# Finer semaphores and earlier issue for the sample memory-cache loads, and the first pre-norm chunk moved forward in the Activation engine's turn between matmul blocks

A Trainium2 kernel in raw Bass, reviewed for correctness before it was run.

## The reference

~~~python
import math
import jax, jax.numpy as jnp
from jax import lax
import numpy as np
D_MODEL = 1024
BATCH = 1
SEQ = 512
DEPTH = 2
DEC_BATCH = 8
DEC_SEQ = 8
PAST_LEN = 1024
PAGE_SIZE = 128
N_A = DEPTH // 2
N_B = DEPTH - N_A
DN_HEADS = 6
DN_DK = 128
DN_DV = 128
DN_CONV = 4
DN_CHUNK = 64
DN_QKV = DN_HEADS * (2 * DN_DK + DN_DV)
DN_WIDTH = DN_HEADS * DN_DV
SB_HEADS = 12
SB_DH = 64
SB_WIDTH = SB_HEADS * SB_DH
SB_BIAS_INIT = -9.0
Q_BLOCK = 128
N_MEM = 256
MEM_HEADS = 4
MEM_DH = 64
MEM_WIDTH = MEM_HEADS * MEM_DH
D_FF = 2816
FFN_CONV = 3
EPS = 1e-6
A_DN_COLS = DN_QKV + DN_WIDTH + 2 * DN_HEADS
A_IN_COLS = A_DN_COLS + MEM_WIDTH
A_MIX = DN_WIDTH + MEM_WIDTH
B_IN_COLS = SB_WIDTH + MEM_WIDTH
B_MIX = SB_WIDTH + MEM_WIDTH
kernel_name = "yoco_deltanet_stickbreaking_decoder_step"
def rms_norm(x, gain):
    xf = x.astype(jnp.float32)
    y = xf * lax.rsqrt(jnp.mean(xf * xf, axis=-1, keepdims=True) + EPS)
    return (y * gain.astype(jnp.float32)).astype(x.dtype)
def l2_normalize(x):
    xf = x.astype(jnp.float32)
    return xf * lax.rsqrt(jnp.sum(xf * xf, axis=-1, keepdims=True) + EPS)
def causal_conv(x, state, w, b=None):
    width, t = w.shape[0], x.shape[1]
    xp = jnp.concatenate([state.astype(x.dtype), x], axis=1)
    y = xp[:, 0:t] * w[0]
    for i in range(1, width):
        y = y + xp[:, i:i + t] * w[i]
    if b is not None:
        y = y + b
    return y, xp[:, xp.shape[1] - (width - 1):]
def gated_delta_rule(q, k, v, beta, g, s0):
    bsz, t, nh, dk = q.shape
    dv = v.shape[-1]
    c = min(DN_CHUNK, t)
    n = -(-t // c)
    pad = n * c - t
    def prep(a):
        a = jnp.pad(a, [(0, 0), (0, pad)] + [(0, 0)] * (a.ndim - 2))
        a = a.reshape((bsz, n, c) + a.shape[2:])
        return jnp.moveaxis(a, 3, 1)
    q, k, v, beta, g = (prep(a) for a in (q * dk ** -0.5, k, v, beta, g))
    gc = jnp.cumsum(g, axis=-1)
    idx = jnp.arange(c)
    tril = idx[:, None] >= idx[None, :]
    strict = idx[:, None] > idx[None, :]
    gamma = jnp.exp(jnp.where(tril, gc[..., :, None] - gc[..., None, :], -jnp.inf))
    kb = k * beta[..., None]
    low = jnp.where(strict, jnp.einsum('bhncd,bhnsd->bhncs', kb, k) * gamma, 0.0)
    rhs = jnp.concatenate([v * beta[..., None], kb * jnp.exp(gc)[..., None]], axis=-1)
    sol = lax.linalg.triangular_solve(jnp.eye(c, dtype=low.dtype) + low, rhs,
                                      left_side=True, lower=True)
    u, w = sol[..., :dv], sol[..., dv:]
    attn = jnp.einsum('bhncd,bhnsd->bhncs', q, k) * gamma
    q_dec = q * jnp.exp(gc)[..., None]
    g_last = gc[..., -1]
    k_dec = k * jnp.exp(g_last[..., None] - gc)[..., None]
    def step(s, xs):
        u_c, w_c, attn_c, qd_c, kd_c, gl_c = xs
        v_new = u_c - jnp.einsum('bhcd,bhde->bhce', w_c, s)
        o = jnp.einsum('bhcd,bhde->bhce', qd_c, s) + jnp.einsum('bhcs,bhse->bhce', attn_c, v_new)
        s = s * jnp.exp(gl_c)[..., None, None] + jnp.einsum('bhcd,bhce->bhde', kd_c, v_new)
        return s, o
    xs = tuple(jnp.moveaxis(a, 2, 0) for a in (u, w, attn, q_dec, k_dec, g_last))
    s_final, o = lax.scan(step, s0, xs)
    o = jnp.transpose(o, (1, 0, 3, 2, 4)).reshape(bsz, n * c, nh, dv)[:, :t]
    return o, s_final
def deltanet_mixer(proj, conv_state, s0, conv_w, a_log, dt_bias, o_gain):
    bsz, t = proj.shape[:2]
    qkv, conv_new = causal_conv(proj[..., :DN_QKV], conv_state, conv_w)
    qkv = jax.nn.silu(qkv)
    hk = DN_HEADS * DN_DK
    q = l2_normalize(qkv[..., :hk].reshape(bsz, t, DN_HEADS, DN_DK))
    k = l2_normalize(qkv[..., hk:2 * hk].reshape(bsz, t, DN_HEADS, DN_DK))
    v = qkv[..., 2 * hk:].reshape(bsz, t, DN_HEADS, DN_DV).astype(jnp.float32)
    z = proj[..., DN_QKV:DN_QKV + DN_WIDTH].reshape(bsz, t, DN_HEADS, DN_DV).astype(jnp.float32)
    b_in = proj[..., DN_QKV + DN_WIDTH:DN_QKV + DN_WIDTH + DN_HEADS].astype(jnp.float32)
    a_in = proj[..., DN_QKV + DN_WIDTH + DN_HEADS:A_DN_COLS].astype(jnp.float32)
    beta = jax.nn.sigmoid(b_in)
    g = -jnp.exp(a_log.astype(jnp.float32)) * jax.nn.softplus(a_in + dt_bias.astype(jnp.float32))
    o, s_new = gated_delta_rule(q, k, v, beta, g, s0.astype(jnp.float32))
    o = rms_norm(o, o_gain) * jax.nn.silu(z)
    return o.reshape(bsz, t, DN_WIDTH).astype(proj.dtype), conv_new, s_new.astype(s0.dtype)
def memory_kv(mem, mem_norm, w_mem_kv):
    mn = rms_norm(mem[None], mem_norm[:, None, None, :])
    kv = jnp.einsum('lbmd,lde->lbme', mn, w_mem_kv)
    shp = kv.shape[:3] + (MEM_HEADS, MEM_DH)
    return kv[..., :MEM_WIDTH].reshape(shp), kv[..., MEM_WIDTH:].reshape(shp)
def memory_attend(q, mk, mv):
    bsz, t = q.shape[:2]
    qh = q.reshape(bsz, t, MEM_HEADS, MEM_DH)
    s = jnp.einsum('bthd,bmhd->bhtm', qh, mk).astype(jnp.float32) * (MEM_DH ** -0.5)
    p = jax.nn.softmax(s, axis=-1).astype(mv.dtype)
    return jnp.einsum('bhtm,bmhd->bthd', p, mv).reshape(bsz, t, MEM_WIDTH)
def conv_ffn(x, state, w_up, conv_w, conv_b, w_down):
    h, state_new = causal_conv(x @ w_up, state, conv_w, conv_b)
    y = jax.nn.gelu(h[..., :D_FF], approximate=True) * h[..., D_FF:]
    return y @ w_down, state_new
def stick_breaking_block(q, k, v, bias, q_pos, k_pos):
    z = jnp.einsum('bqhd,bkhd->bhqk', q, k).astype(jnp.float32) * (SB_DH ** -0.5)
    z = z + bias.astype(jnp.float32)[None, :, None, None]
    mask = k_pos[None, :] < q_pos[:, None]
    log_keep = jnp.where(mask, jax.nn.log_sigmoid(-z), 0.0)
    incl = lax.cumsum(log_keep, axis=3, reverse=True)
    excl = jnp.concatenate([incl[..., 1:], jnp.zeros_like(incl[..., :1])], axis=-1)
    wts = jnp.where(mask, jnp.exp(jax.nn.log_sigmoid(z) + excl), 0.0)
    return jnp.einsum('bhqk,bkhd->bqhd', wts.astype(v.dtype), v)
def stick_breaking(q, k, v, bias, q_pos, k_pos):
    bsz, tq = q.shape[:2]
    qb = min(Q_BLOCK, tq)
    n = -(-tq // qb)
    pad = n * qb - tq
    qp = jnp.pad(q, ((0, 0), (0, pad), (0, 0), (0, 0))).reshape(bsz, n, qb, SB_HEADS, SB_DH)
    qp = jnp.transpose(qp, (1, 0, 2, 3, 4))
    pp = jnp.pad(q_pos, (0, pad)).reshape(n, qb)
    out = lax.map(lambda a: stick_breaking_block(a[0], k, v, bias, a[1], k_pos), (qp, pp))
    return jnp.transpose(out, (1, 0, 2, 3, 4)).reshape(bsz, n * qb, SB_HEADS, SB_DH)[:, :tq]
def run_trunk(x, q_pos, mem_k, mem_v, dn_conv0, dn_s0, ffn_conv0, k_past, v_past, k_pos_past,
              norm_mix_pre, norm_mix_post, norm_ffn_pre, norm_ffn_post,
              w_in_a, w_out_a, dn_conv_w, dn_a_log, dn_dt_bias, dn_o_gain,
              kv_norm, w_kv, w_in_b, w_out_b, sb_bias,
              ffn_w_up, ffn_conv_w, ffn_conv_b, ffn_w_down):
    bsz, t = x.shape[:2]
    h = x
    dn_s_new, dn_conv_new, ffn_conv_new = [], [], []
    k_new = v_new = k_all = v_all = k_pos = None
    for l in range(DEPTH):
        xn = rms_norm(h, norm_mix_pre[l])
        if l < N_A:
            proj = xn @ w_in_a[l]
            dn_out, c_new, s_new = deltanet_mixer(proj[..., :A_DN_COLS], dn_conv0[l], dn_s0[l],
                                                  dn_conv_w[l], dn_a_log[l], dn_dt_bias[l], dn_o_gain[l])
            dn_conv_new.append(c_new)
            dn_s_new.append(s_new)
            mem_out = memory_attend(proj[..., A_DN_COLS:], mem_k[l], mem_v[l])
            mix = jnp.concatenate([dn_out, mem_out], axis=-1) @ w_out_a[l]
        else:
            j = l - N_A
            proj = xn @ w_in_b[j]
            q = proj[..., :SB_WIDTH].reshape(bsz, t, SB_HEADS, SB_DH)
            sb_out = stick_breaking(q, k_all, v_all, sb_bias[j], q_pos, k_pos).reshape(bsz, t, SB_WIDTH)
            mem_out = memory_attend(proj[..., SB_WIDTH:], mem_k[l], mem_v[l])
            mix = jnp.concatenate([sb_out, mem_out], axis=-1) @ w_out_b[j]
        h = h + rms_norm(mix, norm_mix_post[l])
        f, fc_new = conv_ffn(rms_norm(h, norm_ffn_pre[l]), ffn_conv0[l], ffn_w_up[l],
                             ffn_conv_w[l], ffn_conv_b[l], ffn_w_down[l])
        ffn_conv_new.append(fc_new)
        h = h + rms_norm(f, norm_ffn_post[l])
        if l == N_A - 1:
            kv = rms_norm(h, kv_norm) @ w_kv
            k_new = kv[..., :SB_WIDTH].reshape(bsz, t, SB_HEADS, SB_DH)
            v_new = kv[..., SB_WIDTH:].reshape(bsz, t, SB_HEADS, SB_DH)
            k_all = jnp.concatenate([k_past.astype(k_new.dtype), k_new], axis=1)
            v_all = jnp.concatenate([v_past.astype(v_new.dtype), v_new], axis=1)
            k_pos = jnp.concatenate([k_pos_past, q_pos])
    return (h, jnp.stack(dn_s_new), jnp.stack(dn_conv_new), jnp.stack(ffn_conv_new), k_new, v_new)
def setup_inputs(seed: int = 0) -> dict:
    key = jax.random.key(seed)
    ks = iter(jax.random.split(key, 48))
    f32 = jnp.float32
    def nrm(shape, scale=1.0):
        return jax.random.normal(next(ks), shape, f32) * scale
    def gain(shape):
        return 1.0 + nrm(shape, 0.02)
    n_pages = PAST_LEN // PAGE_SIZE
    n_used = DEC_BATCH * n_pages
    n_phys = n_used + max(1, n_used // 4)
    page_table = jax.random.permutation(next(ks), n_phys)[:n_used].reshape(DEC_BATCH, n_pages).astype(jnp.int32)
    dt = jnp.exp(jax.random.uniform(next(ks), (N_A, DN_HEADS), f32,
                                    minval=math.log(1e-3), maxval=math.log(1e-1)))
    return {
        "x_prompt": nrm((BATCH, SEQ, D_MODEL)),
        "x_sample": nrm((DEC_BATCH, DEC_SEQ, D_MODEL)),
        "mem_prompt": nrm((BATCH, N_MEM, D_MODEL)),
        "cache_k": nrm((n_phys, PAGE_SIZE, SB_HEADS, SB_DH)),
        "cache_v": nrm((n_phys, PAGE_SIZE, SB_HEADS, SB_DH)),
        "page_table": page_table,
        "cache_mem_k": nrm((DEPTH, DEC_BATCH, N_MEM, MEM_HEADS, MEM_DH)),
        "cache_mem_v": nrm((DEPTH, DEC_BATCH, N_MEM, MEM_HEADS, MEM_DH)),
        "state_dn": nrm((N_A, DEC_BATCH, DN_HEADS, DN_DK, DN_DV), 0.1),
        "state_dn_conv": nrm((N_A, DEC_BATCH, DN_CONV - 1, DN_QKV)),
        "state_ffn_conv": nrm((DEPTH, DEC_BATCH, FFN_CONV - 1, 2 * D_FF)),
        "norm_mix_pre": gain((DEPTH, D_MODEL)),
        "norm_mix_post": gain((DEPTH, D_MODEL)),
        "norm_ffn_pre": gain((DEPTH, D_MODEL)),
        "norm_ffn_post": gain((DEPTH, D_MODEL)),
        "w_in_a": nrm((N_A, D_MODEL, A_IN_COLS), D_MODEL ** -0.5),
        "w_out_a": nrm((N_A, A_MIX, D_MODEL), A_MIX ** -0.5),
        "dn_conv_w": nrm((N_A, DN_CONV, DN_QKV), DN_CONV ** -0.5),
        "dn_a_log": jnp.log(jax.random.uniform(next(ks), (N_A, DN_HEADS), f32, minval=1.0, maxval=16.0)),
        "dn_dt_bias": dt + jnp.log(-jnp.expm1(-dt)),
        "dn_o_gain": gain((N_A, DN_DV)),
        "kv_norm": gain((D_MODEL,)),
        "w_kv": nrm((D_MODEL, 2 * SB_WIDTH), D_MODEL ** -0.5),
        "w_in_b": nrm((N_B, D_MODEL, B_IN_COLS), D_MODEL ** -0.5),
        "w_out_b": nrm((N_B, B_MIX, D_MODEL), B_MIX ** -0.5),
        "sb_bias": SB_BIAS_INIT + nrm((N_B, SB_HEADS), 0.5),
        "mem_norm": gain((DEPTH, D_MODEL)),
        "w_mem_kv": nrm((DEPTH, D_MODEL, 2 * MEM_WIDTH), D_MODEL ** -0.5),
        "ffn_w_up": nrm((DEPTH, D_MODEL, 2 * D_FF), D_MODEL ** -0.5),
        "ffn_conv_w": nrm((DEPTH, FFN_CONV, 2 * D_FF), FFN_CONV ** -0.5),
        "ffn_conv_b": nrm((DEPTH, 2 * D_FF), 0.01),
        "ffn_w_down": nrm((DEPTH, D_FF, D_MODEL), D_FF ** -0.5),
    }
def reference(x_prompt, x_sample, mem_prompt, cache_k, cache_v, page_table, cache_mem_k, cache_mem_v,
              state_dn, state_dn_conv, state_ffn_conv,
              norm_mix_pre, norm_mix_post, norm_ffn_pre, norm_ffn_post,
              w_in_a, w_out_a, dn_conv_w, dn_a_log, dn_dt_bias, dn_o_gain,
              kv_norm, w_kv, w_in_b, w_out_b, sb_bias, mem_norm, w_mem_kv,
              ffn_w_up, ffn_conv_w, ffn_conv_b, ffn_w_down):
    weights = (norm_mix_pre, norm_mix_post, norm_ffn_pre, norm_ffn_post,
               w_in_a, w_out_a, dn_conv_w, dn_a_log, dn_dt_bias, dn_o_gain,
               kv_norm, w_kv, w_in_b, w_out_b, sb_bias,
               ffn_w_up, ffn_conv_w, ffn_conv_b, ffn_w_down)
    bp, tp = x_prompt.shape[:2]
    dtp = x_prompt.dtype
    mem_k_p, mem_v_p = memory_kv(mem_prompt, mem_norm, w_mem_kv)
    y_prompt, dn_s_p, dn_c_p, ffn_c_p, k_p, v_p = run_trunk(
        x_prompt, jnp.arange(tp, dtype=jnp.int32), mem_k_p, mem_v_p,
        jnp.zeros((N_A, bp, DN_CONV - 1, DN_QKV), dtp),
        jnp.zeros((N_A, bp, DN_HEADS, DN_DK, DN_DV), dtp),
        jnp.zeros((DEPTH, bp, FFN_CONV - 1, 2 * D_FF), dtp),
        jnp.zeros((bp, 0, SB_HEADS, SB_DH), dtp), jnp.zeros((bp, 0, SB_HEADS, SB_DH), dtp),
        jnp.zeros((0,), jnp.int32), *weights)
    bs, ts = x_sample.shape[:2]
    past_len = page_table.shape[1] * cache_k.shape[1]
    k_past = cache_k[page_table].reshape(bs, past_len, SB_HEADS, SB_DH)
    v_past = cache_v[page_table].reshape(bs, past_len, SB_HEADS, SB_DH)
    y_sample, dn_s_s, dn_c_s, ffn_c_s, k_s, v_s = run_trunk(
        x_sample, past_len + jnp.arange(ts, dtype=jnp.int32), cache_mem_k, cache_mem_v,
        state_dn_conv, state_dn, state_ffn_conv,
        k_past, v_past, jnp.arange(past_len, dtype=jnp.int32), *weights)
    return (y_prompt, y_sample, dn_s_p, dn_c_p, ffn_c_p, k_p, v_p, mem_k_p, mem_v_p,
            dn_s_s, dn_c_s, ffn_c_s, k_s, v_s)
_drawn_inputs = setup_inputs
def setup_inputs(seed=0):
    import zlib
    import numpy as np
    out = dict(_drawn_inputs(seed))
    spreads = {}
    factors = {'norm_ffn_post': 3.559,
     'dn_o_gain': 3.332,
     'kv_norm': 2.726,
     'mem_norm': 2.902,
     'ffn_conv_b': 5.122}
    for name, (base, spread) in spreads.items():
        noise = np.random.default_rng([zlib.crc32(name.encode()), seed]).standard_normal(out[name].shape)
        drawn = base * np.exp(spread * noise) if base else spread * noise
        out[name] = __import__('jax').numpy.asarray(drawn.astype(out[name].dtype))
    for name, factor in factors.items():
        out[name] = (out[name] * factor).astype(out[name].dtype)
    return out
~~~

## The kernel before

This version passed the check below.

Parts that the change does not touch are left out, as marked.

~~~python
from contextlib import ExitStack
import numpy as np
import concourse.bass as bass
from concourse import mybir
from concourse.alu_op_type import AluOpType as ALU
ACT = mybir.ActivationFunctionType
F32 = mybir.dt.float32
F32R = mybir.dt.float32r
I32 = mybir.dt.int32
AX_X = mybir.AxisListType.X
P = 128
D_MODEL = 1024
KD = D_MODEL // P
SEQ = 512
DEC_B, DEC_T = 8, 8
NS = DEC_B * DEC_T
NT = SEQ + NS
HALF = NT // 2
DN_H = 6
QKV = 3 * DN_H
DN_TAPS, FF_TAPS = 4, 3
FF = 2816 // P
SB_H, DH = 12, 64
SBC = SB_H * DH // P
MEMC = 2
N_MEM = 256
PAGES = 8
NC = PAGES + 1
QC = 2 * DEC_T
ZW = PAGES * P + NS
SLOT = KD * P
THIRDS = [KD, KD, FF - 2 * KD]
NEG = -1.0e30
EPS = 1e-6
EXP_LN = "natural_log_exp_and_others"
SILU, GELU = "silu_and_others", "gelu_apprx_tanh_and_others"
NCH = SEQ // P
KVR = SBC * NT + NCH * SBC * P + SBC * P
ARENA = (QKV + DN_H + 2 * KD) * NT + KVR
CH = ARENA // NT
LEVELS = 7
LEVELS_S = 3
# ... lines 43 to 58 left out
SETS = 6
# ... lines 60 to 78 left out
UNIT_PLAN = [("in_a", QKV + DN_H + MEMC), ("out_a", KD), ("up0", 2 * FF), ("down0", 3 * KD), ("k", SBC), ("v", SBC),
             ("in_b", SBC + MEMC), ("out_b", KD), ("up1", 2 * FF), ("down1", 3 * KD), ("mem0", 4), ("mem1", 4)]
UNITS = dict(UNIT_PLAN)
PLAIN = ("mem0", "mem1")
XSPLIT = [("in_a", KD), ("out_a", KD), ("up0", 2 * KD), ("down0", FF), ("k", 2 * KD), ("in_b", KD), ("out_b", KD), ("up1", 2 * KD),
# ... lines 84 to 99 left out
GAINS = ["mem0", "mem1", "mix_pre0", "mix_post0", "ffn_pre0", "ffn_post0", "kv", "mix_pre1", "mix_post1",
         "ffn_pre1", "ffn_post1"]
def build(nc, d):
    with ExitStack() as ctx:
        def sb(name, *shape, dt=F32):
            return ctx.enter_context(nc.sbuf_tensor(name, list(shape), dt))
        def sem(name):
            return ctx.enter_context(nc.semaphore(name))
        PB = ctx.enter_context(nc.psum_tensor("PB", [P, 8, 512], F32))
# ... lines 109 to 111 left out
        BIG, MIX, XN = (QKV + DN_H), (QKV + DN_H) + KD, (QKV + DN_H) + 2 * KD
# ... lines 113 to 149 left out
        CSB = P + SEQ + SETS * NS + 2 * SB_H
        sq = allv[:, BIG - 2:BIG, :]
        A, R = slice(0, KD), slice(MIX, XN)
        M, U, Z = slice(BIG, MIX), slice(KD, 2 * KD), slice(2 * KD, BIG)
        PLACE = {"in_a": (Z, R, M), "out_a": (M, R, M), "k": (U, R, M), "in_b": (A, Z, A), "out_b": (M, R, M)}
# ... lines 155 to 157 left out
        AHEAD = 6
        hi_row = [0, 1, *range(18, FF), *range(2, 18)]
        parts = {(p.start, p.stop): nc.alloc_sbuf_tensor_at(f"parts{p.start}_{p.stop}", [P, p.stop - p.start, NT], F32R,
                                                            offset=at + 4 * NT * p.start)
                 for p in (A, R, M, Z, slice(0, FF), slice(FF, 2 * FF))}
        PLACE["v"] = PLACE["k"]
        PLACE = {n: (allv[:, x, :], parts[h.start, h.stop], parts[lo.start, lo.stop]) for n, (x, h, lo) in PLACE.items()}
        outv = allv[:, A, :]
        downv = allv[:, 2 * FF:2 * FF + KD, :]
        epsc, alog, dtb, ogain = small[:, 0:1], small[:, 1:7], small[:, 7:13], small[:, 13:14]
        nalog = small[:, 14:20]
        onec = small[:, 32:33]
        o = KVR - (2 * (SEQ + 3) + 2 * DEC_B * 11 + 3 * NT)
        rawp = kvr[:, o:o + 2 * (SEQ + 3)].rearrange("p (a n) -> p a n", a=2)
        o += 2 * (SEQ + 3)
        raws = kvr[:, o:o + 2 * DEC_B * 11].rearrange("p (a b n) -> p a b n", a=2, b=DEC_B)
        o += 2 * DEC_B * 11
        acc = kvr[:, o:o + 2 * NT].rearrange("p (a n) -> p a n", a=2)
        o += 2 * NT
        gate = kvr[:, o:o + NT]
        kvT = kvr[:, 0:SBC * NT].rearrange("p (c n) -> p c n", c=SBC)
        o = SBC * NT
        vtok = kvr[:, o:o + NCH * SBC * P].rearrange("p (t n) -> p t n", t=NCH)
        o += NCH * SBC * P
        vnew64 = kvr[:, o:o + SBC * P]
        w_full = [sem("w_full0"), sem("w_full1")]
        hi_ready, lo_ready, xhi, xlo = (sem(n) for n in ("hi_ready", "lo_ready", "xhi", "xlo"))
        unit_done, evacuated = sem("unit_done"), sem("evacuated")
        mem_loaded, loaded, consts_b = sem("mem_loaded"), sem("loaded"), sem("consts_b")
        first_in, x_in = sem("first_in"), [sem(f"x_in{c}") for c in range(KD)]
        mem_w, mem_scaled = [sem(f"mem_w{x}") for x in range(4)], sem("mem_scaled")
        mem_done, mem_out, z_gated = sem("mem_done"), sem("mem_out"), sem("z_gated")
        sq_ready, sq_summed, rstd_ready, normed = sem("sq_ready"), sem("sq_summed"), sem("rstd_ready"), sem("normed")
        post_sq, post_added, post_summed, scaled = sem("post_sq"), sem("post_added"), sem("post_summed"), sem("scaled")
        tapped = sem("tapped")
        dve_own, act_own, pool_own = sem("dve_own"), sem("act_own"), sem("pool_own")
        conv_done, tail_kept, gated = sem("conv_done"), sem("tail_kept"), sem("gated")
        y_ready, pads_ready, pads_zeroed = sem("y_ready"), sem("pads_ready"), sem("pads_zeroed")
        stored = sem("stored")
        state_in = sem("state_in")
        zeroed = sem("zeroed")
        tk_pe, tk_act, tk_dve = sem("tk_pe"), sem("tk_act"), sem("tk_dve")
        v_turned, v_read = sem("v_turned"), sem("v_read")
        kv_stored, mkv_stored, queries = sem("kv_stored"), sem("mkv_stored"), sem("queries")
        mem_in = [sem("mem_in0"), sem("mem_in1")]
        hid = sem("hid")
        ba_done, ba_out = sem("ba_done"), sem("ba_out")
        ba_rows = rstd[0:2 * DN_H, :]
        half_done, half_out = sem("half_done"), sem("half_out")
        n_stored = [0]
        def store(eng, out, src):
            eng.dma_start(out, src).then_inc(stored, 16)
            n_stored[0] += 16
        class Own:
            def __init__(self, s):
                self.sem, self.value = s, 0
            def inc(self):
                self.value += 1
                return 1
        dv, ac, po = Own(dve_own), Own(act_own), Own(pool_own)
        norm_no = [0]
        NORMS = ["mix_pre0", "mem", "mix_post0", "ffn_pre0", "ffn_post0", "kv", "mix_post1", "ffn_pre1", "ffn_post1"]
        RSTDS = [1 if n in ("mix_pre0", "mem") else 2 for n in NORMS]
        stat = {n: sum(RSTDS[:i + 1]) for i, n in enumerate(NORMS)}
        SQUARES = [0 if "post" in n else KD * r for n, r in zip(NORMS, RSTDS)]
        POSTS = [n for n in NORMS if "post" in n]
        EARLY = [2 if n.startswith("mix") else 1 for n in POSTS]
        early = {n: sum(EARLY[:i]) for i, n in enumerate(POSTS)}
        PART = [slice(b * HALF, (b + 1) * HALF) for b in range(2)]
        squares = {n: sum(SQUARES[:i]) for i, n in enumerate(NORMS)}
        xflat = xnT[:, :, :].rearrange("p c n -> p (c n)")
        HW = DN_H * P
        def tile6(i):
            if i < 6:
                a = xflat[:, i * HW:(i + 1) * HW]
            else:
                a = kvr[:, (i - 6) * HW:(i - 5) * HW]
            return a.rearrange("p (h n) -> p h n", h=DN_H)
        (qn, kn, eg, ktk, vb, wk, gamT, LT, Tm, TT, M1, BT, WTn, qdec, Sst) = (tile6(i) for i in range(15))
        sqq, sqk, rq, rk = Tm, TT, M1, BT
        bigv = big[:, :].rearrange("p (c n) -> p c n", n=NT)
        ug, ib = vb, wk
        vst = WTn
        vnew, osq, ro = BT, M1, Tm
        S8 = [bigv[:, 8 * x:8 * x + 8, c * P:(c + 1) * P] for c in range(3) for x in range(2)]
        qw = qdec.rearrange("p h (x b t) -> p h b x t", x=2, b=DEC_B)
        mask4 = small[0:NS, 44:48]
        vmask = [a[0:NS, :, :].rearrange("p h n -> p (h n)")[:, 0:512].rearrange("p (b n) -> p b n", b=4)
                 for a in (LT, WTn, kn)]
        G = range(2)
# ... lines 248 to 293 left out
        MEM_SLOTS = [0, 1, 0, 1, 2, 3, 0, 1]
        MEM_TURN = [1, 1, 2, 2, 1, 1, 3, 3]
# ... lines 296 to 300 left out
        MEM_LOADS, LOADS = 16 * 5, 16 * 11
# ... lines 302 to 350 left out
        HID = {n: (i + 1) * 2 * KD for i, n in enumerate(["mix_post0", "ffn_post0", "mix_post1", "ffn_post1"])}
        def post_buffer(k):
            return sqsum if k == 0 else (sqone, sqtwo)[k % 2]
        ADDED, SQS = KD - 1, KD + 2
# ... lines 355 to 401 left out
        PRE = {"in_a": "mix_pre0", "up0": "ffn_pre0", "up1": "ffn_pre1", "k": "kv", "in_b": "mix_pre1"}
        def x_lo_half(dve, name, b, c):
            _, h, lo = PLACE[name]
            dve.wait_ge(xhi, X0[name] + KD * b + c + 1)
            nc.vector.scalar_tensor_tensor(out=lo[:, c, PART[b]], in0=hT[:, c, PART[b]],
                                           scalar=gains[:, GAINS.index(PRE[name]), c:c + 1],
                                           in1=h[:, c, PART[b]].bitcast(F32), op0=ALU.mult, op1=ALU.subtract).then_inc(xlo, 1)
        def act_x_of(act, name, c):
            _, h, _ = PLACE[name]
            nc.scalar.activation(h[:, c, :], hT[:, c, :], ACT.Copy,
                                 scale=gains[:, GAINS.index(PRE[name]), c:c + 1]).then_inc(xhi, 1)
        def act_pre_in(act):
            norm = PRE["in_a"]
            for c in range(KD):
                act.wait_ge(x_in[c], 16)
                act_x_of(act, "in_a", c)
                if c >= 2:
                    act.wait_ge(sq_summed, squares[norm] + c - 1)
                nc.scalar.activation(sq[:, c % 2, :], hT[:, c, :], ACT.Square).then_inc(sq_ready, 1)
                if c < 2:
                    act_hi(act, "in_a", 0, c)
            act.wait_ge(sq_summed, squares[norm] + KD)
            for b in range(2):
                last = act_rstd(act, rstd_in, b, b * HALF, HALF)
            act_exp(act, rstd_in, NT, last)
        def act_pre(act, name, after, b, c):
            _, h, _ = PLACE[name]
            norm = PRE[name]
            at = squares[norm] + KD * b
            act.wait_ge(hid, HID[after] - 2 * KD + KD * b + c + 1)
            nc.scalar.activation(h[:, c, PART[b]], hT[:, c, PART[b]], ACT.Copy,
                                 scale=gains[:, GAINS.index(norm), c:c + 1]).then_inc(xhi, 1)
            if c >= 2:
                act.wait_ge(sq_summed, at + c - 1)
            nc.scalar.activation(sq[:, c % 2, PART[b]], hT[:, c, PART[b]], ACT.Square).then_inc(sq_ready, 1)
        def act_turn(act, name, post, dst, then):
            u0, wide, k = UNIT0[name], name.startswith("out"), KD - 1
            end, n = u0 + UNITS[name], 1 if wide else 3
            if wide:
                act.wait_ge(half_done, early[post] + 1)
                act_squares(act, post, k - 1, 0, 0)
                act_scaled(act, post, k - 1, 0, dst, 0).then_inc(half_out, 1)
            act.wait_ge(half_done, early[post] + (2 if wide else 1))
            act_squares(act, post, k, 1, 0)
            act_post(act, post, 0)
            act_scaled(act, post, k, 1, dst, 0).then_inc(half_out, 1)
            act.wait_ge(unit_done, end - 1)
            if then:
                act_hi(act, name, 0, 0, UNITS[name])
            if wide:
                act_squares(act, post, k - 1, 0, 1)
                act_scaled(act, post, k - 1, 0, dst, 1).then_inc(evacuated, 1)
            def late_squares():
                act.wait_ge(unit_done, end)
                act_squares(act, post, k, 1, 1)
            def late_scaled():
                act_post(act, post, 1)
                act_scaled(act, post, k, 1, dst, 1).then_inc(evacuated, n)
            if not then:
                late_squares()
                late_scaled()
                return
            norm = PRE[then]
            for c in range(KD):
                act_pre(act, then, post, 0, c)
                if c == 2:
                    late_squares()
                    act_hi(act, name, 0, 1, UNITS[name])
                if c == 3:
                    late_scaled()
            for c in range(KD):
                act_pre(act, then, post, 1, c)
                if c == 1:
                    act.wait_ge(sq_summed, squares[norm] + KD)
                    act_factor(act, rstd_in, 0)
            act.wait_ge(sq_summed, squares[norm] + 2 * KD)
            act_factor(act, rstd_in, 1)
        def dve_turn(dve, name, post, src, then):
            wide, end = name.startswith("out"), UNIT0[name] + UNITS[name]
            s0 = HID[post] - 2 * KD
            for b in range(2):
                dve.wait_ge(rstd_ready, stat[post] - 1 + b)
                for k in range(KD + 2):
                    if k < KD:
                        if k == KD - 2 and wide:
                            dve.wait_ge(evacuated if b else half_out, end - 1 if b else early[post] + 1)
                        if k == KD - 1:
                            dve.wait_ge(evacuated if b else half_out, end if b else early[post] + (2 if wide else 1))
                        nc.vector.tensor_tensor(src[:, k, PART[b]], src[:, k, PART[b]], rstd[:, PART[b]], ALU.mult).then_inc(scaled, 1)
                    if 0 < k <= KD:
                        dve.wait_ge(scaled, s0 + KD * b + k)
                        nc.vector.tensor_tensor(hT[:, k - 1, PART[b]], hT[:, k - 1, PART[b]], src[:, k - 1, PART[b]],
                                                ALU.add).then_inc(hid, 1)
                    if then and k >= 2:
                        x_lo_half(dve, then, b, k - 2)
                    if b == 0 and k == 2:
                        if then:
                            dve_lo(dve, name, 0, 0, UNITS[name])
                        if wide:
                            dve_sum(dve, post, KD - 2, 1)
                    if b == 0 and k == 4 and then:
                        dve_lo(dve, name, 0, 1, UNITS[name])
        def act_hi(act, name, i, k, first=0):
            u = UNIT0[name] + first + k
            act.wait_ge(w_full[k], 16 * i + (u // 2 + 1) * 16)
            if not isinstance(i, int) or 2 * i + u > 1:
                act.wait_ge(unit_done, 2 * i + (u - 1))
# ... lines 509 to 676 left out
        def dve_normed(dve, name, u, dst, scale=None):
            k = u % 2
            dve.wait_ge(rstd_ready, stat["mix_pre0" if name == "in_a" else "kv"])
            dve.wait_ge(unit_done, UNIT0[name] + u + 1)
            for b in range(2):
# ... lines 682 to 688 left out
        def row(a, c, lo=0, hi=NT):
            if isinstance(c, int):
                return a[:, c, lo:hi]
            return a[:, bass.ds(c, 1), lo:hi].rearrange("p a n -> p (a n)")
        def act_out(act, name, post, then):
            u0 = UNIT0[name]
            for k in range(KD - 2):
# ... lines 696 to 698 left out
                act_scaled(act, post, k, k % 2, outv).then_inc(evacuated, 1)
            act_turn(act, name, post, outv, then)
        def dve_out(dve, name, post, then):
            for k in range(KD - 2):
                dve_lo(dve, name, 0, k % 2, k // 2 * 2 + 2)
                if k:
                    dve_sum(dve, post, k)
            dve_sum(dve, post, KD - 2, 0)
            dve_turn(dve, name, post, outv, then)
        def act_down(act, name, post, then):
            u0 = UNIT0[name]
            for w in range(3 * KD - 2):
# ... lines 711 to 713 left out
                if w % 3 == 2:
                    act_squares(act, post, m, m % 2)
                    act_scaled(act, post, m, m % 2, downv).then_inc(evacuated, 3)
            act_turn(act, name, post, downv, then)
        def dve_down(dve, name, post, then):
            for w in range(3 * KD - 2):
                dve_lo(dve, name, 0, w % 2, w // 2 * 2 + 2)
                if w % 3 == 2 and w // 3:
                    dve_sum(dve, post, w // 3)
            dve_turn(dve, name, post, downv, then)
        conv_base = {"in_a": 0, "up0": QKV, "up1": QKV + 2 * FF}
        def scalar_of(a, c, j):
# ... lines 726 to 854 left out
        TILES = [(P, 0, NCH), (NS, NCH, NCH + 1)]
# ... lines 856 to 972 left out
        def dn_pe(pe, s, c, before, levels, T, sample):
# ... lines 974 to 976 left out
            S_ = s["pe"].sem
# ... lines 978 to 1115 left out
            for h in range(DN_H):
                wait("dve", f"vm{h}")
                if h >= 2:
                    wait("dve", f"sn{h - 2}")
# ... lines 1120 to 1189 left out
        def dn_dve(dve, s, c, before, levels, T, sample, cols, out):
# ... lines 1191 to 1261 left out
            def oz(g):
                wait("dve", f"on{g}")
                nc.vector.tensor_tensor(out(g), heads(qn, g, P, T), cols(3, g), ALU.mult).then_inc(S_, mark(f"oz{g}"))
            def vm(h):
                wait("act", f"vn{h // 3}")
                if h >= 3:
                    wait("pe", f"sb{h - 3}")
                nc.vector.tensor_tensor(vmask[h % 3], vnew[0:T, h, :].unsqueeze(1).to_broadcast([T, 4, P]),
                                        mask4.unsqueeze(2).to_broadcast([T, 4, P]), ALU.mult).then_inc(S_, mark(f"vm{h}"))
            def sn(h):
                wait("pe", f"sb{h}")
# ... lines 1273 to 1276 left out
            if sample:
                for k in range(2):
                    dve.wait_ge(mem_done, NCH + 1 + k)
                    dve.wait_ge(mem_out, NCH + 1 + k)
                    dve_mem_key(dve, mkv[:, 1, 0, k, :], 6 + k)
                for step, i in ((vm, 0), (vm, 1), (vm, 2), (sn, 0), (vm, 3), (sn, 1), (vm, 4), (sn, 2), (vm, 5), (sn, 3),
                                (on, 0), (on, 1), (sn, 4), (oz, 0), (sn, 5), (oz, 1)):
                    step(i)
# ... lines 1285 to 1345 left out
                    after(i, value)
            fn(eng, dn_s, NCH, (dn_p, NCH - 1), LEVELS_S, NS, True, *extra(NCH))
        def pe_mem_kv(pe, i, value):
            pe.wait_ge(mem_scaled, 2 * i + (value + 1))
            mem_unit(pe, value, 3)
        def dve_mem_kv(dve, i, value):
            dve.wait_ge(mem_done, 2 * i + (value + 1))
            if value == 0:
                dve_mem_key(dve, mkv[:, 0, 0, bass.ds(i, 1), :].rearrange("p a n -> p (a n)"), 3)
            else:
                for t in range(2):
                    last = nc.vector.tensor_scalar(mkv[:, 0, 1, t, bass.ds(i * P, P)], PB[:, 3, t * P:(t + 1) * P],
                                                   rcm[:, t:t + 1], None, ALU.mult)
                last.then_inc(mem_out, 1)
        def pool_mem_kv(pool, i, value):
            pool.wait_ge(mem_w[value], 16 * i + 16)
            pool_mem_w(pool, value, mem_slot[value], 0)
        xs_ = xflat
        prob = [xs_[:, i * 1024:(i + 1) * 1024].rearrange("p (h m) -> p h m", h=4) for i in range(2)]
        probT = [xs_[:, i * 1024:(i + 1) * 1024].rearrange("p (x t) -> p x t", x=8) for i in range(2, 4)]
        vmax, vsum, vrec = ([small[:, o_:o_ + 4], small[:, o_ + 13:o_ + 17]] for o_ in (20, 24, 28))
        m_asked, m_scored, m_maxed, m_exped, m_scaled = (sem(f"m_{n}") for n in ("asked", "scored", "maxed", "exped", "scaled"))
        m_turned, m_copied, m_mixed, m_out = (sem(f"m_{n}") for n in ("turned", "copied", "mixed", "out"))
        m_moved, m_back = sem("m_moved"), sem("m_back")
        def nth(layer, t):
            return (NCH + 1) * layer + t + 1
        memkv = [(a[:, 0:2048].rearrange("p (b c m) -> p b c m", b=4, c=MEMC),
                  a[:, 2048:4096].rearrange("p (b c f) -> p b c f", b=4, c=2)) for a in (membuf, big[:, 7168:11264])]
        def pe_mem(pe, layer):
            mk, mv = mkv[:, layer, 0, :, :], mkv[:, layer, 1, :, :]
            def scores(t):
                if t >= 2:
                    pe.wait_ge(m_exped, nth(layer, t - 2))
                for x in range(4):
                    e, f = x // 2, x % 2
                    last = nc.tensor.matmul(PB[:, 2 * (t % 2) + e, f * N_MEM:(f + 1) * N_MEM],
                                            mq[64 * e:64 * e + 64, f, t * P:(t + 1) * P],
                                            mk[64 * e:64 * e + 64, f, :], start=True, stop=True)
                last.then_inc(m_scored, 1)
            def sample_scores():
                pe.wait_ge(m_asked, layer + 1)
                pe.wait_ge(m_exped, nth(layer, NCH - 2))
                for g in G:
                    pe.wait_ge(mem_in[g], 32 * (layer + 1))
                    for b in range(4):
                        for f in range(MEMC):
                            last = nc.tensor.matmul(PB[32 * b:32 * b + 32, g, 0:N_MEM], qmblk[:, f, 4 * g + b, :],
                                                    memkv[g][0][:, b, f, :], start=f == 0, stop=f == MEMC - 1)
                last.then_inc(m_scored, 1)
            def turn(t):
                pe.wait_ge(m_scaled, nth(layer, t))
                if t:
                    pe.wait_ge(m_copied, nth(layer, t - 1))
                for x in range(8 if t < NCH else 4):
                    last = nc.tensor.transpose(PB[:, 4 + x // 4, (x % 4) * P:(x % 4 + 1) * P],
                                               prob[t % 2][:, x // 2, (x % 2) * P:(x % 2 + 1) * P], ident)
                last.then_inc(m_turned, 1)
            def mixed(t):
                pe.wait_ge(m_copied, nth(layer, t))
                if t >= 2:
                    pe.wait_ge(m_out, nth(layer, t - 2))
                for x in range(4):
                    e, f = x // 2, x % 2
                    h = 2 * f + e
                    for mc in range(2):
                        last = nc.tensor.matmul(PB[64 * e:64 * e + 64, 6 + t % 2, f * P:(f + 1) * P],
                                                mv[:, mc, h * DH:(h + 1) * DH], probT[t % 2][:, 2 * x + mc, :],
                                                start=mc == 0, stop=mc == 1)
                last.then_inc(m_mixed, 1)
            def sample_mixed():
                pe.wait_ge(m_copied, nth(layer, NCH))
                for g in G:
                    for mc in range(2):
                        for b in range(4):
                            last = nc.tensor.matmul(PB[32 * b:32 * b + 32, 2 + g, 0:MEMC * P],
                                                    probT[0][:, 2 * g + mc, 32 * b:32 * b + 32], memkv[g][1][:, b, mc, :],
                                                    start=mc == 0, stop=mc == 1)
                last.then_inc(m_mixed, 1)
                pe.wait_ge(m_moved, layer + 1)
                for x in range(4):
                    last = nc.tensor.transpose(PB[:, 6, x * P:(x + 1) * P], prob[0][:, 2 + x // 2, x % 2 * P:(x % 2 + 1) * P],
                                               ident)
                last.then_inc(m_back, 1)
            if layer:
                pe.wait_ge(evacuated, UNIT0["in_b"] + UNITS["in_b"])
            else:
                pe.wait_ge(dn_s["dve"].sem, dn_s["dve"].at("oz1"))
            scores(0)
            scores(1)
            for t in range(NCH):
                if t + 2 < NCH:
                    scores(t + 2)
                elif t + 2 == NCH:
                    sample_scores()
                turn(t)
                if t:
                    mixed(t - 1)
            turn(NCH)
            mixed(NCH - 1)
            sample_mixed()
        def act_mem(act, layer):
            def exped(t):
                act.wait_ge(m_maxed, nth(layer, t))
                if t >= 2:
                    act.wait_ge(m_turned, nth(layer, t - 2))
                for h in range(4 if t < NCH else 2):
                    src = (PB[:, 2 * (t % 2) + h // 2, (h % 2) * N_MEM:(h % 2 + 1) * N_MEM] if t < NCH
                           else PB[:, h, 0:N_MEM])
                    last = nc.scalar.activation(prob[t % 2][:, h, :], src, ACT.Exp, bias=vmax[t % 2][:, h:h + 1],
                                                accum_out=vsum[t % 2][:, h:h + 1])
                last.then_inc(m_exped, 1)
            def copied(t):
                act.wait_ge(m_turned, nth(layer, t))
                if t >= 2:
                    act.wait_ge(m_mixed, nth(layer, t - 2))
                if t < NCH:
# ... lines 1462 to 1531 left out
        ON_BANK = [(0,), (1, 3), (2,)]
        PAST = PAGES * P
# ... lines 1534 to 1537 left out
        SLOTS, GRAN = 6, 2048
# ... lines 1539 to 1593 left out
        def pe_set_z(pe, k):
            S = st["pe"]
# ... lines 1596 to 1618 left out
        def pe_set_r(pe, k):
            S = st["pe"]
# ... lines 1621 to 1624 left out
        def pe_set_t(pe, k):
            S = st["pe"]
# ... lines 1627 to 1633 left out
        def pe_set_a(pe, k, bb):
            S = st["pe"]
# ... lines 1636 to 1698 left out
        def act_set_t(act, k):
            S = st["act"]
# ... lines 1701 to 1705 left out
        def act_set_m(act, k):
            S = st["act"]
# ... lines 1708 to 1723 left out
        def act_set_y(act, k):
            S = st["act"]
# ... lines 1726 to 1732 left out
        def act_set_s(act, k):
            S = st["act"]
# ... lines 1735 to 1738 left out
        def act_set_w(act, k):
            S = st["act"]
            act.wait_ge(st["dve"].sem, st["dve"].at("d", k - 1))
            nc.scalar.activation(zS, zS, ACT.Exp).then_inc(S.sem, S.mark("xw"))
        def act_set_o(act, k, bb):
            S = st["act"]
# ... lines 1745 to 1813 left out
        def dve_set_t(dve, k):
            S = st["dve"]
            dve.wait_ge(st["pe"].sem, st["pe"].at("t1", k))
            nc.vector.tensor_copy(wT[:, 4:8, :], PB[:, 5, :].rearrange("p (c r) -> p c r", c=4)).then_inc(S.sem, S.mark("t1"))
        def dve_set_k(dve, k):
            S = st["dve"]
# ... lines 1820 to 1824 left out
        def dve_set_s(dve, k):
            S = st["dve"]
            dve.wait_ge(st["act"].sem, st["act"].at("xl", k - 1))
            nc.vector.tensor_tensor(sS, sS, zS, ALU.max).then_inc(S.sem, S.mark("s"))
        def dve_set_c(dve, k):
            S = st["dve"]
# ... lines 1831 to 1833 left out
        def dve_set_d(dve, k):
            S = st["dve"]
# ... lines 1836 to 2098 left out
        def _(sp):
# ... lines 2100 to 2122 left out
                load(mem_loaded, a[:, 0:2 * N_MEM].rearrange("p (c n) -> p c n", c=2),
                     d["memT"][2 * x:2 * x + 2].rearrange("c p n -> p c n"))
            for c in (6, 7):
                load(mem_loaded, mem_x(c), d["memT"][c])
            def feed(name, first=0, count=None):
                n = UNITS[name] if count is None else count
                def pair(i, first):
                    u0, s0 = UNIT0[name] + first, SPLIT0[name] + first
                    for k in range(2):
                        sp.wait_ge(lo_ready, 2 * i + (s0 + k - 1))
                        r = 2 * i + (u0 + k)
                        src = d["w8"][r] if isinstance(r, int) else d["w8"][bass.ds(r, 1), :, :].rearrange("a p n -> p (a n)")
                        sp.dma_start(ring[:, k, :], src).then_inc(w_full[k], 16)
                if first == 0:
                    pair(0, 0)
                    first, n = 2, n - 2
                if n == 2:
                    pair(0, first)
                elif n:
                    with sp.Fori(0, n // 2) as i:
                        pair(i, first)
            feed("in_a", first=2, count=UNITS["in_a"] - 2)
            feed("out_a", count=2)
            sp.wait_ge(unit_done, UNIT0["out_a"])
            def mem_weights(n):
                u = 4 * (n // 4) + (n % 2 * 2 + n % 4 // 2 if n < 4 else n % 4)
                sp.dma_start(mem_slot[MEM_SLOTS[n]], d["w8"][UNIT0["mem0"] + u]).then_inc(mem_w[MEM_SLOTS[n]], 16)
            for n in (0, 1, 4, 5):
                mem_weights(n)
            for c, n in enumerate((2, 3, 6, 7)):
                if c < 3:
                    sp.wait_ge(dn_p["dve"].sem, dn_p["dve"].at("oz1", c))
                    for h in range(2 * c, 2 * c + 2):
                        sp.dma_start(S8[h], d["state_dn"][h]).then_inc(s8_in, 16)
                sp.wait_ge(mem_done, c + 1)
                mem_weights(n)
            sp.wait_ge(dn_p["dve"].sem, dn_p["dve"].at("s5", NCH - 1))
            store(sp, d["o_dns_p"], Sst[:, :, :])
            for h in range(DN_H):
                sp.wait_ge(dn_s["dve"].sem, dn_s["dve"].at(f"sn{h}"))
                sp.dma_start(d["o_dns_s"][h], S8[h]).then_inc(s8_out, 16)
            sp.wait_ge(mem_out, 9)
            store(sp, d["o_mkv"], mkv[:, :, :, :, :].rearrange("p l w c n -> p (l w c n)"))
            sp.wait_ge(s8_out, 16 * DN_H)
            def mem_load(layer, g):
                km, vm = memkv[g]
                sp.dma_start(km[:, :, :, :].rearrange("p b c m -> p b (c m)"),
                             d["cache_mk"][layer, 4 * g:4 * g + 4].rearrange("b p n -> p b n")).then_inc(mem_in[g], 16)
                sp.dma_start(vm[:, :, :, :].rearrange("p b c m -> p b (c m)"),
                             d["cache_mv"][layer, 4 * g:4 * g + 4].rearrange("b p n -> p b n")).then_inc(mem_in[g], 16)
            mem_load(0, 0)
            sp.wait_ge(dn_s["dve"].sem, dn_s["dve"].at("oz1"))
            mem_load(0, 1)
            feed("out_a", first=2, count=KD - 2)
            feed("up0")
            feed("down0")
            feed("k")
            feed("v")
            page_at = {}
            def page_number(at):
                return sp.value_load(pages[0:1, at:at + 1])
            def keep_pages(pair):
                page_at.clear()
                for at in range(2 * pair * PAGES, 2 * (pair + 1) * PAGES):
                    page_at[at] = page_number(at)
            def page_loads(n):
                kind, k, bb, span = grans[n]
                cache = d[f"{kind}pages"]
                pair, f0 = block_of(k, 0)
                wide = 256 if k % 3 == 1 else 512
                to = slot(n).rearrange("p (c n) -> p c n", n=wide)
                if n >= SLOTS:
                    sp.wait_ge(page_used, n - SLOTS + 1)
                for x in range(gran_pages[n]):
                    at = (2 * (pair + x // 4) + bb) * PAGES + 4 * span + x % 4
                    page = page_at[at] if at in page_at else page_number(at)
                    sp.dma_start(to[:, x, :], cache[bass.ds(page, 1), :, f0 * P:f0 * P + wide].rearrange(
                        "a p n -> p (a n)")).then_inc(page_in[n % SLOTS], 16)
            feed("in_b")
            sp.wait_ge(evacuated, UNIT0["in_b"])
            sp.wait_ge(v_read, SBC)
            sp.dma_start(d["o_k"], kvT[:, :, :]).then_inc(kv_stored, 16)
            sp.dma_start(d["o_v"], vtok[:, :, :]).then_inc(kv_stored, 16)
            sp.dma_start(d["o_vs"], vnew64[0:NS, :]).then_inc(kv_stored, 16)
            sp.wait_ge(unit_done, UNIT0["out_b"])
            mem_load(1, 0)
            mem_load(1, 1)
            feed("out_b", count=2)
            keep_pages(0)
            for n in range(3):
                page_loads(n)
            sp.wait_ge(m_mixed, nth(1, NCH))
            for n in range(3, len(grans)):
                kind, k, bb, span = grans[n]
                if kind == "k" and k > 1 and k != 4 and (bb, span) == (0, 0):
                    keep_pages(block_of(k, 0)[0])
                page_loads(n)
            feed("out_b", first=2, count=KD - 2)
            feed("up1")
            feed("down1")
            for b in range(2):
                for k in range(0, KD, 2):
                    sp.wait_ge(hid, HID["ffn_post1"] - 2 * KD + KD * b + k + 2)
                    store(sp, d["o_y"][k:k + 2, :, PART[b]].rearrange("c p n -> p c n"), hT[:, k:k + 2, PART[b]])
            sp.wait_ge(kv_stored, 16 * 3)
            sp.wait_ge(stored, n_stored[0])
def kernel(**inputs):
    from concourse.bacc import Bacc
    from concourse.bass_utils import run_bass_kernel_spmd
    x = {n: np.asarray(a) for n, a in inputs.items()}
    A = np.ascontiguousarray
    nu = D_MODEL // P
    def units(w):
        return w.reshape(nu, P, -1, P).transpose(2, 1, 0, 3).reshape(-1, P, nu * P)
    def down_units(w):
        r = w.reshape(FF, P, nu, P).transpose(2, 1, 0, 3)
        r = np.concatenate([r, np.zeros((nu, P, 3 * KD - FF, P), w.dtype)], 2)
        return r.reshape(nu, P, 3, KD * P).transpose(0, 2, 1, 3).reshape(-1, P, KD * P)
    def halves(a):
        return a.reshape(a.shape[:-1] + (2, FF, P)).swapaxes(-3, -2).reshape(a.shape)
    def chunks(a):
        r = a.reshape(a.shape[:-1] + (-1, P))
        return np.moveaxis(r, (-1, -2), (0, 1))
    def bias_rows(b):
        r = np.zeros((2, 4, 4, DEC_T), b.dtype)
        r[:, :, 0:2] = np.concatenate([b, np.zeros(4, b.dtype)]).reshape(2, 4, 2)[..., None]
        return A(r.reshape(2, P).T)
    zcols = (QKV + DN_H) * P
    wa, wb = x["w_in_a"][0], x["w_in_b"][0]
    parts = {"mem0": x["w_mem_kv"][0], "mem1": x["w_mem_kv"][1],
# ... lines 2253 to 2260 left out
    arrays = {
# ... lines 2262 to 2274 left out
        "state_dn": A(x["state_dn"][0].transpose(1, 2, 0, 3)),
        "cache_mk": A(x["cache_mem_k"].reshape(2, DEC_B, N_MEM, MEMC, P).transpose(0, 1, 4, 3, 2).reshape(2, DEC_B, P, -1)),
        "cache_mv": A(x["cache_mem_v"].reshape(2, DEC_B, 2, P, MEMC * P).transpose(0, 1, 3, 2, 4).reshape(2, DEC_B, P, -1)),
        "kpages": A(x["cache_k"].reshape(n_phys, P, SBC, P).transpose(0, 3, 2, 1).reshape(n_phys, P, SBC * P)),
        "vpages": A(x["cache_v"].reshape(n_phys, P, SBC * P)),
# ... lines 2280 to 2286 left out
    d = {n: nc.dram_tensor(f"in_{n}", a.shape, mybir.dt.from_np(a.dtype), kind="ExternalInput").ap() for n, a in arrays.items()}
    d.update({n: nc.dram_tensor(n, s, F32, kind="ExternalOutput").ap() for n, s in outs.items()})
# ... lines 2289 to 2309 left out
~~~

## The change

The memory keys and values of the sample batch get separate semaphores, so that score matmuls wait only for keys and the mixing matmuls wait for values. The first layer-0 group is fetched before the deltanet state stores have drained, and layer 1 fetches both key groups before the value groups. In `act_turn`, the first chunk of the next block's input is produced as soon as the first residual half is available, so that Vector can begin its low part while TensorE finishes the second half.

~~~diff
--- before.py
+++ after.py
@@ -198,9 +198,9 @@
         zeroed = sem("zeroed")
         tk_pe, tk_act, tk_dve = sem("tk_pe"), sem("tk_act"), sem("tk_dve")
         v_turned, v_read = sem("v_turned"), sem("v_read")
         kv_stored, mkv_stored, queries = sem("kv_stored"), sem("mkv_stored"), sem("queries")
-        mem_in = [sem("mem_in0"), sem("mem_in1")]
+        mem_k_in, mem_v_in = ([sem(f"mem_{x}_in{g}") for g in range(2)] for x in "kv")
         hid = sem("hid")
         ba_done, ba_out = sem("ba_done"), sem("ba_out")
         ba_rows = rstd[0:2 * DN_H, :]
         half_done, half_out = sem("half_done"), sem("half_out")
@@ -444,8 +444,10 @@
             act.wait_ge(half_done, early[post] + (2 if wide else 1))
             act_squares(act, post, k, 1, 0)
             act_post(act, post, 0)
             act_scaled(act, post, k, 1, dst, 0).then_inc(half_out, 1)
+            if then:
+                act_pre(act, then, post, 0, 0)
             act.wait_ge(unit_done, end - 1)
             if then:
                 act_hi(act, name, 0, 0, UNITS[name])
             if wide:
@@ -461,9 +463,9 @@
                 late_squares()
                 late_scaled()
                 return
             norm = PRE[then]
-            for c in range(KD):
+            for c in range(1, KD):
                 act_pre(act, then, post, 0, c)
                 if c == 2:
                     late_squares()
                     act_hi(act, name, 0, 1, UNITS[name])
@@ -1385,9 +1387,9 @@
             def sample_scores():
                 pe.wait_ge(m_asked, layer + 1)
                 pe.wait_ge(m_exped, nth(layer, NCH - 2))
                 for g in G:
-                    pe.wait_ge(mem_in[g], 32 * (layer + 1))
+                    pe.wait_ge(mem_k_in[g], 16 * (layer + 1))
                     for b in range(4):
                         for f in range(MEMC):
                             last = nc.tensor.matmul(PB[32 * b:32 * b + 32, g, 0:N_MEM], qmblk[:, f, 4 * g + b, :],
                                                     memkv[g][0][:, b, f, :], start=f == 0, stop=f == MEMC - 1)
@@ -1414,8 +1416,9 @@
                 last.then_inc(m_mixed, 1)
             def sample_mixed():
                 pe.wait_ge(m_copied, nth(layer, NCH))
                 for g in G:
+                    pe.wait_ge(mem_v_in[g], 16 * (layer + 1))
                     for mc in range(2):
                         for b in range(4):
                             last = nc.tensor.matmul(PB[32 * b:32 * b + 32, 2 + g, 0:MEMC * P],
                                                     probT[0][:, 2 * g + mc, 32 * b:32 * b + 32], memkv[g][1][:, b, mc, :],
@@ -2162,18 +2165,20 @@
                 sp.wait_ge(dn_s["dve"].sem, dn_s["dve"].at(f"sn{h}"))
                 sp.dma_start(d["o_dns_s"][h], S8[h]).then_inc(s8_out, 16)
             sp.wait_ge(mem_out, 9)
             store(sp, d["o_mkv"], mkv[:, :, :, :, :].rearrange("p l w c n -> p (l w c n)"))
+            def mem_k_load(layer, g):
+                sp.dma_start(memkv[g][0][:, :, :, :].rearrange("p b c m -> p b (c m)"),
+                             d["cache_mk"][layer, 4 * g:4 * g + 4].rearrange("b p n -> p b n")).then_inc(mem_k_in[g], 16)
+            def mem_v_load(layer, g):
+                sp.dma_start(memkv[g][1][:, :, :, :].rearrange("p b c m -> p b (c m)"),
+                             d["cache_mv"][layer, 4 * g:4 * g + 4].rearrange("b p n -> p b n")).then_inc(mem_v_in[g], 16)
+            mem_k_load(0, 0)
+            mem_v_load(0, 0)
             sp.wait_ge(s8_out, 16 * DN_H)
-            def mem_load(layer, g):
-                km, vm = memkv[g]
-                sp.dma_start(km[:, :, :, :].rearrange("p b c m -> p b (c m)"),
-                             d["cache_mk"][layer, 4 * g:4 * g + 4].rearrange("b p n -> p b n")).then_inc(mem_in[g], 16)
-                sp.dma_start(vm[:, :, :, :].rearrange("p b c m -> p b (c m)"),
-                             d["cache_mv"][layer, 4 * g:4 * g + 4].rearrange("b p n -> p b n")).then_inc(mem_in[g], 16)
-            mem_load(0, 0)
             sp.wait_ge(dn_s["dve"].sem, dn_s["dve"].at("oz1"))
-            mem_load(0, 1)
+            mem_k_load(0, 1)
+            mem_v_load(0, 1)
             feed("out_a", first=2, count=KD - 2)
             feed("up0")
             feed("down0")
             feed("k")
@@ -2204,10 +2209,12 @@
             sp.dma_start(d["o_k"], kvT[:, :, :]).then_inc(kv_stored, 16)
             sp.dma_start(d["o_v"], vtok[:, :, :]).then_inc(kv_stored, 16)
             sp.dma_start(d["o_vs"], vnew64[0:NS, :]).then_inc(kv_stored, 16)
             sp.wait_ge(unit_done, UNIT0["out_b"])
-            mem_load(1, 0)
-            mem_load(1, 1)
+            for g in range(2):
+                mem_k_load(1, g)
+            for g in range(2):
+                mem_v_load(1, g)
             feed("out_b", count=2)
             keep_pages(0)
             for n in range(3):
                 page_loads(n)
~~~

## The check

The check is the build for the chip, then a run in the instruction-level simulator with its race detector on. The run must end, and the outputs must be finite and agree with the reference within bounds. The ways it can end:

A. it passes
B. a data race: two accesses to the same memory (SBUF, PSUM or DRAM) that nothing orders, a PSUM bank conflict among them
C. a semaphore race: a wait that different increments can meet, or an increment or clear that is not ordered with a wait and can change what the wait sees
D. deadlock or hang: instructions wait on each other for ever, whether the build finds the cycle, the simulator stops, or the run times out
E. NaN or inf turns up in an output or on the way
F. wrong values: finite, but they differ from the reference by more than the check allows
G. a read of memory that was never written or still holds another tile's data, or an access out of bounds
H. the build refuses the kernel: no space, an operand or instruction that the hardware rules do not allow, or a check of the builder such as low-precision accumulation
I. the chip stops the program with an error

## The review, before the run

**Semaphore counts.** `mem_in[g]` took two DMAs per layer and was waited at 32 and 64. Now `mem_k_in[g]` and `mem_v_in[g]` each take one DMA of 16 per layer and are waited at `16 * (layer + 1)`.
- No semaphore has two DMAs in flight. The layer-1 loads follow `sp.wait_ge(unit_done, UNIT0["out_b"])`, which TensorE reaches only after both layer-0 waits.
- `sample_mixed` reads `memkv[g][1]` and now has its own wait per `g`. `sample_scores` reads only `memkv[g][0]`. Every read is covered.
- Two more semaphores are no strain. No visible use of the name `mem_in` remains.

**Early load of group 0.** It now precedes `sp.wait_ge(s8_out, 16 * DN_H)`.
- `s8_out` protects `S8`, which lies in `bigv`: rows 0–15, flat columns 0–9215 of `big`.
- Group 0 goes to `membuf`, a different buffer by every visible use. Its likely earlier tenants are the four memory weight slots, which `sp.wait_ge(mem_out, 9)` retires. That wait still comes first, as do all the `sn{h}` waits.
- Group 1 is `big[:, 7168:11264]` and does overlap `S8`. It still follows both `s8_out` and `oz1`.

**Reuse at layer 1.** Page loads from `n = 3` wait for `m_mixed` at `nth(1, NCH)`. The matmul that raises it comes after both value waits, so no load is still in flight. Reordering keys before values changes no address.

**Deadlock in `act_turn`.** Activation now blocks on `hid` before it waits for `unit_done` at `end - 1`.
- The value needed is `HID[after] - 2*KD + 1`, which `dve_turn` raises at b=0, k=1.
- Before that, Vector needs `rstd_ready` at `stat[post] - 1`, given by `act_post(act, post, 0)` earlier in Activation's stream, and its own `scaled`.
- The `half_out` waits come at k = 6 and 7. The `xhi` wait and the `dve_lo` for the next block come at k = 2. None stands in front of the first `hid`.
- In `dve_out`, `dve_sum(dve, post, KD - 2, 0)` needs squares that Activation has already issued.
- Afterwards `act_hi` runs before `act_pre(0,1)`. That call needs `hid` from k=2, which Vector raises before its `dve_lo`. No cycle appears.
- The loop becomes `range(1, KD)`, so the counts and order of `xhi` and `sq_ready` are unchanged.

**Overwriting live operands (least trusted).** The early call writes `h[:, 0, PART[0]]` and `sq[:, 0, PART[0]]`, and Vector's `x_lo_half` can then write `lo[:, 0, PART[0]]`, while TensorE may still be on the second half of the last two units.
- For `out_*` the input is R/M, rows 24–39. The next block probably uses the same rows, since `hi_row` sends exactly the high rows 24–39 last.
- For `down0` the next block is `k`, again R/M, which falls inside the high rows 22–43. `sq` is rows 22–23.
- So the rows do alias, and only the column halves separate them. Activation has already waited for `half_done` at `early + 2` (wide) or `early + 1`, so all first-half matmuls have completed. What remains reads `PART[1]`, columns 288–575, while the writes touch columns 0–287.
- The old code already had this overlap against the last unit, since the wait for `end` came only at c == 2.

**PSUM.** The moved call touches SBUF only. TensorE's sum of the first pre-norm square may now run beside Activation's second-half read of unit `KD - 2`. That is a conflict only if the sum uses that output bank, which is in code not shown. Later sums already overlap the other output's second half, so separate sum banks are likely.

**Numerics.** The operations and operands are the same. `sq[:, 0, PART[0]]` needs no new wait, because its previous norm was fully summed. The Copy and Square functions are not new at this place in the stream.

Chances: A 87%, B 6%, C 1%, D 3%, E 0.5%, F 1%, G 0.5%, H 1%, I 0%.

Forecast: A

## The result

The version passed the check. It also gave the right result on a Trainium2 chip.

## Why

**Cache semaphores.** The old `mem_in[g]` took two DMAs a layer and was waited at `32 * (layer + 1)`. Each new semaphore takes one DMA of 16 a layer and is waited at `16 * (layer + 1)`. The keys are read only after `pe.wait_ge(mem_k_in[g], 16 * (layer + 1))`, and the values only after `pe.wait_ge(mem_v_in[g], 16 * (layer + 1))` in `sample_mixed`. Layer 1's loads stand behind `sp.wait_ge(unit_done, UNIT0["out_b"])`, a count that TensorE reaches only after both layer-0 waits, so no increment of layer 1 can meet a wait of layer 0.

Two slips would have broken this (not run).
- Keeping one semaphore and waiting for 16 would let early completions of the value DMA fill the key DMA's count. The Trainium skill, "DMA: Bandwidth & Descriptors", reports stale data from two DMAs in flight on one semaphore.
- Leaving out the value wait would leave the read of `memkv[1][1]` without order, because the score matmuls no longer imply that those values have landed.

**Earlier fetch of group 0.** The first group goes to `membuf`, and `sp.wait_ge(mem_out, 9)` still precedes it. `S8` covers rows 0–15 of `bigv`, columns 0–383 of each row, so it reaches flat column 9023 of `big`. Group 1 starts at column 7168 and overlaps it. Group 1 stays behind `sp.wait_ge(s8_out, 16 * DN_H)`.

**The moved chunk, as overwriting.** The early `act_pre(act, then, post, 0, 0)` writes columns 0–287 (`PART[0]`, with `HALF` 288) of rows that the running block may still use as operands. The wait on `half_done` just above it, at `early[post] + 2` or `+ 1`, means, by its name and use, that the first-half matmuls are finished, since matmuls complete in program order. The matmuls still to come then read columns 288–575. Where the rows alias, that wait and the column split are the protection: a full-width write at this place would have raced with the second half (not run). `down0` followed by `k` points to the alias: `R` and `M` are rows 24–39, inside rows 22–43, which `parts` suggests are the high rows of `down0`, and `sq` is rows 22–23.

**The moved chunk, as waiting.** In code order, Activation now has `act_post(act, post, 0)`, the `half_out` increment, the early chunk, then `act_hi` for slot 0. Vector has, in `dve_turn`, the wait on `rstd_ready`, the first `hid` at k=1, the second at k=2, then `x_lo_half` and `dve_lo` for slot 0. The early chunk needs only the first `hid`, and Vector needs nothing later of Activation to raise it.

The margin is narrow. Chunk 2 needs the third `hid`, raised at k=3, behind that `dve_lo`. Had chunk 2 also been moved in front of `act_hi`, Activation would have waited for the third `hid`. Vector would have waited in `dve_lo` for the weights that `act_hi` prepares. That is a deadlock (not run; it assumes that `dve_lo` waits for `act_hi`'s output). A call placed above `act_post` would also have locked (not run), if `act_post` raises `rstd_ready`, as its place suggests.

**Counts.** The loop became `range(1, KD)`, so each chunk is still produced once and in the same order. Leaving it at `range(KD)` would have produced chunk 0 twice and shifted every later `xhi` and `sq_ready` count.

**Not settled.** The bank used by TensorE's sum of squares, the tenants of `membuf`, and the matmuls that raise `half_done` with the columns they read are in lines not printed. The passing run shows no conflict there, but not the reason. Nothing shown says whether the change is faster.

## On a chip

A simulator pass with a race detector leaves the real timing of DMA completions and engines open. The Trainium skill, "DMA: Bandwidth & Descriptors", says that only the full count of 16 shows that the data has landed, and the code waits for that full count on each of the new semaphores, which have one DMA in flight at a time. The run on a Trainium2 chip was right, but nothing shown says how many runs that was.

## The review in hindsight

The forecast was right. The step that decided it was the column argument: "all first-half matmuls have completed. What remains reads `PART[1]`, columns 288–575, while the writes touch columns 0–287." It did not rely on the rows being separate; it assumed that they alias, and found the wait on `half_done` that protects the columns.

The second deciding step was the order of waits in front of the moved chunk: "None stands in front of the first `hid`." That places both engines' instructions in order before ruling out a cycle. The review went on to chunk 1 but not to chunk 2, where the margin ends; the order of both against `act_hi` did not change.

Some points rested on inference and were marked so, among them the earlier tenants of `membuf` ("likely") and the PSUM bank of the square sum. Both depend on lines left out. The meaning of `half_done` and the columns of the remaining matmuls also depend on lines left out, and the review stated them as fact; the passing run does not contradict them.

## What to carry to other kernels

When one completion semaphore is split by buffer, check that each reader is still ordered after a wait for the full count of its own buffer's semaphore, including the reader that was covered only through an earlier wait. When a producer is moved ahead of a wait, find what still orders it against the last readers of the bytes it overwrites, down to column ranges in SBUF; in PSUM, check by bank and quadrant, since disjoint columns of one bank still collide. Then list both engines' instructions in order and find the last item that can move before each waits for the other.
